# Moving part of the weight-ring low-half subtraction from the Pool engine to the Vector engine around the gate-matrix phase

A Trainium2 kernel in raw Bass, reviewed for correctness before it was run.

## The reference

~~~python
import math
import jax, jax.numpy as jnp
from jax import lax
import numpy as np
D_MODEL = 2048
BATCH = 1
SEQ = 256
DEPTH = 1
HEAD_DIM = 128
N_MIX_HEADS = D_MODEL // HEAD_DIM
NSA_HEADS = N_MIX_HEADS // 2
NSA_KV_GROUPS = 2
NSA_HPG = NSA_HEADS // NSA_KV_GROUPS
NSA_CMP_STRIDE = 16
NSA_CMP_LEN = 2 * NSA_CMP_STRIDE
NSA_SEL_BLOCK = 64
NSA_TOPN = 16
NSA_WINDOW = 512
NSA_FORCE_BONUS = 1.0e4
MOBA_HEADS = N_MIX_HEADS - NSA_HEADS
MOBA_BLOCK = 256
MOBA_TOPK = 3
Q_BLK = 64
MEM_LEN = 256
XA_HEADS = 4
XA_DIM = 128
PEER_HEADS = 8
PEER_NKEYS = 128
PEER_NEXPERTS = PEER_NKEYS * PEER_NKEYS
PEER_QDIM = 256
PEER_TOPK = 16
PEER_TOK_BLK = 128
DN_ALPHA = (2 * DEPTH) ** 0.25
DN_BETA = (8 * DEPTH) ** -0.25
LN_EPS = 1e-5
NSA_Q_COLS = NSA_HEADS * HEAD_DIM
NSA_KV_COLS = NSA_KV_GROUPS * HEAD_DIM
NSA_GATE_COLS = NSA_HEADS * 3
MOBA_COLS = MOBA_HEADS * HEAD_DIM
IN_SPLITS = [NSA_Q_COLS] + [NSA_KV_COLS] * 6 + [NSA_GATE_COLS] + [MOBA_COLS] * 3
IN_COLS = sum(IN_SPLITS)
kernel_name = 'nsa_moba_peer_deepnorm_hybrid'
def _alibi_slopes():
    s = 2.0 ** (-8.0 * (np.arange(N_MIX_HEADS) + 1) / N_MIX_HEADS)
    s = s.astype(np.float32)
    return (jnp.asarray(s[0::2]).reshape(NSA_KV_GROUPS, NSA_HPG), jnp.asarray(s[1::2]))
def _layernorm(x, g, b):
    xf = x.astype(jnp.float32)
    mu = xf.mean(-1, keepdims=True)
    var = jnp.square(xf - mu).mean(-1, keepdims=True)
    return ((xf - mu) * lax.rsqrt(var + LN_EPS) * g.astype(jnp.float32) + b.astype(jnp.float32)).astype(x.dtype)
def _masked_softmax(s, mask):
    s = jnp.where(mask, s, -jnp.inf)
    m = jnp.max(s, -1, keepdims=True)
    m = jnp.where(jnp.isfinite(m), m, 0.0)
    e = jnp.where(mask, jnp.exp(s - m), 0.0)
    d = e.sum(-1, keepdims=True)
    return e / jnp.where(d > 0, d, 1.0)
def _gather_blocks(kb, idx):
    return jax.vmap(jax.vmap(lambda t, i: t[i]))(kb, idx)
def _compress(raw, pe, w1, w2):
    B, S, G, dk = raw.shape
    c = raw.reshape(B, S // NSA_CMP_STRIDE, NSA_CMP_STRIDE, G, dk)
    blocks = jnp.concatenate([c[:, :-1], c[:, 1:]], axis=2) + pe[:, None, :]
    hid = jax.nn.gelu(jnp.einsum('bnlgd,lde->bnge', blocks, w1))
    return jnp.einsum('bnge,ef->bgnf', hid, w2)
def _cmp_to_sel(p, n_sel):
    r = NSA_SEL_BLOCK // NSA_CMP_STRIDE
    nc = p.shape[-1]
    total = r * n_sel + 1
    pp = jnp.pad(p, [(0, 0)] * (p.ndim - 1) + [(1, total - nc - 1)])
    return pp[..., :r * n_sel].reshape(*p.shape[:-1], n_sel, r).sum(-1) + pp[..., r::r]
def _hybrid_mixer(x, w_in, pe_k, w1_k, w2_k, pe_v, w1_v, w2_v, w_out):
    B, S, _ = x.shape
    dt = x.dtype
    f32 = jnp.float32
    s_pad = -(-S // MOBA_BLOCK) * MOBA_BLOCK
    xp = jnp.pad(x, ((0, 0), (0, s_pad - S), (0, 0)))
    n_cmp = s_pad // NSA_CMP_STRIDE - 1
    n_sel = s_pad // NSA_SEL_BLOCK
    n_mb = s_pad // MOBA_BLOCK
    top_n = min(NSA_TOPN, n_sel)
    top_m = min(MOBA_TOPK, n_mb)
    G, HG, dk = NSA_KV_GROUPS, NSA_HPG, HEAD_DIM
    scale = HEAD_DIM ** -0.5
    slope_n, slope_m = _alibi_slopes()
    proj = jnp.einsum('bsd,de->bse', xp, w_in)
    nq, kc, vc, ks, vs, kw, vw, gl, mq, mk, mv = jnp.split(proj, list(np.cumsum(IN_SPLITS)[:-1]), axis=-1)
    nq = nq.reshape(B, s_pad, G, HG, dk).transpose(0, 2, 3, 1, 4) * scale
    kc = _compress(kc.reshape(B, s_pad, G, dk), pe_k, w1_k, w2_k)
    vc = _compress(vc.reshape(B, s_pad, G, dk), pe_v, w1_v, w2_v)
    cmp_end = jnp.arange(n_cmp) * NSA_CMP_STRIDE + (NSA_CMP_LEN - 1)
    heads_g = lambda a: a.reshape(B, s_pad, G, dk).transpose(0, 2, 1, 3)
    ks_blk = heads_g(ks).reshape(B, G, n_sel, NSA_SEL_BLOCK, dk)
    vs_blk = heads_g(vs).reshape(B, G, n_sel, NSA_SEL_BLOCK, dk)
    wpad = ((0, 0), (0, 0), (NSA_WINDOW, 0), (0, 0))
    kw = jnp.pad(heads_g(kw), wpad)
    vw = jnp.pad(heads_g(vw), wpad)
    gates = jax.nn.sigmoid(gl.astype(f32)).reshape(B, s_pad, NSA_HEADS, 3)
    heads_m = lambda a: a.reshape(B, s_pad, MOBA_HEADS, HEAD_DIM).transpose(0, 2, 1, 3)
    mq = heads_m(mq) * scale
    mk = heads_m(mk)
    mv = heads_m(mv)
    mk_blk = mk.reshape(B, MOBA_HEADS, n_mb, MOBA_BLOCK, HEAD_DIM)
    mv_blk = mv.reshape(B, MOBA_HEADS, n_mb, MOBA_BLOCK, HEAD_DIM)
    k_mean = mk_blk.mean(axis=3)
    def chunk(c):
        q0 = c * Q_BLK
        t = q0 + jnp.arange(Q_BLK)
        q = lax.dynamic_slice_in_dim(nq, q0, Q_BLK, axis=3)
        dist_c = (t[:, None] - cmp_end[None, :]).astype(f32)
        s_c = jnp.einsum('bghqd,bgnd->bghqn', q, kc).astype(f32) - slope_n[:, :, None, None] * dist_c
        p_c = _masked_softmax(s_c, cmp_end[None, :] <= t[:, None])
        o_c = jnp.einsum('bghqn,bgnd->bghqd', p_c.astype(dt), vc)
        imp = _cmp_to_sel(p_c.sum(axis=2), n_sel)
        j = jnp.arange(n_sel)[None, :]
        cur = (t // NSA_SEL_BLOCK)[:, None]
        forced = (j == 0) | (j == cur) | (j == cur - 1)
        sel_score = jnp.where(j * NSA_SEL_BLOCK <= t[:, None], imp + jnp.where(forced, NSA_FORCE_BONUS, 0.0), -jnp.inf)
        _, sel_idx = lax.top_k(sel_score, top_n)
        k_g = _gather_blocks(ks_blk, sel_idx)
        v_g = _gather_blocks(vs_blk, sel_idx)
        pos_s = sel_idx[..., None] * NSA_SEL_BLOCK + jnp.arange(NSA_SEL_BLOCK)
        dist_s = (t[None, None, :, None, None] - pos_s)[:, :, None]
        s_s = jnp.einsum('bghqd,bgqnkd->bghqnk', q, k_g).astype(f32) - slope_n[:, :, None, None, None] * dist_s.astype(f32)
        n_keys = top_n * NSA_SEL_BLOCK
        p_s = _masked_softmax(s_s.reshape(B, G, HG, Q_BLK, n_keys), (dist_s >= 0).reshape(B, G, 1, Q_BLK, n_keys))
        o_s = jnp.einsum('bghqk,bgqkd->bghqd', p_s.astype(dt), v_g.reshape(B, G, Q_BLK, n_keys, dk))
        k_w = lax.dynamic_slice_in_dim(kw, q0, NSA_WINDOW + Q_BLK, axis=2)
        v_w = lax.dynamic_slice_in_dim(vw, q0, NSA_WINDOW + Q_BLK, axis=2)
        pos_w = q0 - NSA_WINDOW + jnp.arange(NSA_WINDOW + Q_BLK)
        dist_w = t[:, None] - pos_w[None, :]
        m_w = (dist_w >= 0) & (dist_w < NSA_WINDOW) & (pos_w[None, :] >= 0)
        s_w = jnp.einsum('bghqd,bgkd->bghqk', q, k_w).astype(f32) - slope_n[:, :, None, None] * dist_w.astype(f32)
        p_w = _masked_softmax(s_w, m_w)
        o_w = jnp.einsum('bghqk,bgkd->bghqd', p_w.astype(dt), v_w)
        g = lax.dynamic_slice_in_dim(gates, q0, Q_BLK, axis=1).reshape(B, Q_BLK, G, HG, 3).transpose(0, 2, 3, 1, 4)
        o_nsa = (g[..., 0:1] * o_c + g[..., 1:2] * o_s + g[..., 2:3] * o_w).astype(dt)
        o_nsa = o_nsa.transpose(0, 3, 1, 2, 4).reshape(B, Q_BLK, NSA_Q_COLS)
        qm = lax.dynamic_slice_in_dim(mq, q0, Q_BLK, axis=2)
        cb = q0 // MOBA_BLOCK
        past = jnp.arange(n_mb) < cb
        gate = jnp.where(past, jnp.einsum('bhqd,bhnd->bhqn', qm, k_mean).astype(f32), -jnp.inf)
        _, bidx = lax.top_k(gate, top_m)
        valid = bidx < cb
        km_g = _gather_blocks(mk_blk, bidx)
        vm_g = _gather_blocks(mv_blk, bidx)
        pos_p = bidx[..., None] * MOBA_BLOCK + jnp.arange(MOBA_BLOCK)
        dist_p = (t[:, None, None] - pos_p).astype(f32)
        s_p = jnp.einsum('bhqd,bhqnkd->bhqnk', qm, km_g).astype(f32) - slope_m[:, None, None, None] * dist_p
        n_past = top_m * MOBA_BLOCK
        m_p = jnp.broadcast_to(valid[..., None], s_p.shape).reshape(B, MOBA_HEADS, Q_BLK, n_past)
        k_cur = lax.dynamic_slice_in_dim(mk, cb * MOBA_BLOCK, MOBA_BLOCK, axis=2)
        v_cur = lax.dynamic_slice_in_dim(mv, cb * MOBA_BLOCK, MOBA_BLOCK, axis=2)
        pos_c = cb * MOBA_BLOCK + jnp.arange(MOBA_BLOCK)
        dist_cur = t[:, None] - pos_c[None, :]
        s_cur = jnp.einsum('bhqd,bhkd->bhqk', qm, k_cur).astype(f32) - slope_m[:, None, None] * dist_cur.astype(f32)
        m_cur = jnp.broadcast_to(dist_cur >= 0, s_cur.shape)
        p_m = _masked_softmax(jnp.concatenate([s_p.reshape(B, MOBA_HEADS, Q_BLK, n_past), s_cur], -1),
                              jnp.concatenate([m_p, m_cur], -1)).astype(dt)
        o_m = (jnp.einsum('bhqk,bhqkd->bhqd', p_m[..., :n_past], vm_g.reshape(B, MOBA_HEADS, Q_BLK, n_past, HEAD_DIM))
               + jnp.einsum('bhqk,bhkd->bhqd', p_m[..., n_past:], v_cur))
        o_m = o_m.transpose(0, 2, 1, 3).reshape(B, Q_BLK, MOBA_COLS)
        return jnp.concatenate([o_nsa, o_m], axis=-1)
    out = lax.map(chunk, jnp.arange(s_pad // Q_BLK))
    out = out.transpose(1, 0, 2, 3).reshape(B, s_pad, NSA_Q_COLS + MOBA_COLS)[:, :S]
    return jnp.einsum('bse,ed->bsd', out, w_out)
def _memory_xattn(h, mem, w_q, w_kv, w_o):
    B, S, _ = h.shape
    M = mem.shape[1]
    q = jnp.einsum('bsd,de->bse', h, w_q).reshape(B, S, XA_HEADS, XA_DIM) * XA_DIM ** -0.5
    kv = jnp.einsum('bmd,de->bme', mem, w_kv).reshape(B, M, 2, XA_HEADS, XA_DIM)
    s = jnp.einsum('bshd,bmhd->bhsm', q, kv[:, :, 0]).astype(jnp.float32)
    p = jax.nn.softmax(s, axis=-1).astype(h.dtype)
    o = jnp.einsum('bhsm,bmhd->bshd', p, kv[:, :, 1]).reshape(B, S, XA_HEADS * XA_DIM)
    return jnp.einsum('bse,ed->bsd', o, w_o)
def _peer(h, w_q, sub_keys, exp_u, exp_v):
    B, S, D = h.shape
    dt = h.dtype
    T = B * S
    K = PEER_TOPK
    def block(xb):
        tb = xb.shape[0]
        q = jnp.einsum('td,de->te', xb, w_q).reshape(tb, PEER_HEADS, 2, PEER_QDIM // 2)
        s = jnp.einsum('thcd,hckd->thck', q, sub_keys).astype(jnp.float32)
        sv, si = lax.top_k(s, K)
        cand = (sv[:, :, 0, :, None] + sv[:, :, 1, None, :]).reshape(tb, PEER_HEADS, K * K)
        cidx = (si[:, :, 0, :, None] * PEER_NKEYS + si[:, :, 1, None, :]).reshape(tb, PEER_HEADS, K * K)
        top_v, top_j = lax.top_k(cand, K)
        eidx = jnp.take_along_axis(cidx, top_j, axis=-1)
        gw = jax.nn.softmax(top_v, axis=-1)
        u = exp_u[eidx]
        v = exp_v[eidx]
        a = jax.nn.gelu(jnp.einsum('td,thkd->thk', xb, u).astype(jnp.float32))
        return jnp.einsum('thk,thkd->td', (gw * a).astype(dt), v)
    out = lax.map(block, h.reshape(T // PEER_TOK_BLK, PEER_TOK_BLK, D))
    return out.reshape(B, S, D)
def setup_inputs(seed: int = 0) -> dict:
    key = jax.random.key(seed)
    ks = jax.random.split(key, 24)
    nrm = lambda k, shape, s: jax.random.normal(k, shape, jnp.float32) * s
    L = DEPTH
    return {
        'x': nrm(ks[0], (BATCH, SEQ, D_MODEL), 1.0),
        'mem': nrm(ks[1], (BATCH, MEM_LEN, D_MODEL), 1.0),
        'w_in': nrm(ks[2], (L, D_MODEL, IN_COLS), D_MODEL ** -0.5),
        'cmp_pe_k': nrm(ks[3], (L, NSA_CMP_LEN, HEAD_DIM), 0.1),
        'cmp_w1_k': nrm(ks[4], (L, NSA_CMP_LEN, HEAD_DIM, HEAD_DIM), (NSA_CMP_LEN * HEAD_DIM) ** -0.5),
        'cmp_w2_k': nrm(ks[5], (L, HEAD_DIM, HEAD_DIM), HEAD_DIM ** -0.5),
        'cmp_pe_v': nrm(ks[6], (L, NSA_CMP_LEN, HEAD_DIM), 0.1),
        'cmp_w1_v': nrm(ks[7], (L, NSA_CMP_LEN, HEAD_DIM, HEAD_DIM), (NSA_CMP_LEN * HEAD_DIM) ** -0.5),
        'cmp_w2_v': nrm(ks[8], (L, HEAD_DIM, HEAD_DIM), HEAD_DIM ** -0.5),
        'w_out': nrm(ks[9], (L, NSA_Q_COLS + MOBA_COLS, D_MODEL), DN_BETA * (NSA_Q_COLS + MOBA_COLS) ** -0.5),
        'ln1_g': 1.0 + nrm(ks[10], (L, D_MODEL), 0.01),
        'ln1_b': nrm(ks[11], (L, D_MODEL), 0.01),
        'xa_wq': nrm(ks[12], (L, D_MODEL, XA_HEADS * XA_DIM), D_MODEL ** -0.5),
        'xa_wkv': nrm(ks[13], (L, D_MODEL, 2 * XA_HEADS * XA_DIM), D_MODEL ** -0.5),
        'xa_wo': nrm(ks[14], (L, XA_HEADS * XA_DIM, D_MODEL), DN_BETA * (XA_HEADS * XA_DIM) ** -0.5),
        'ln2_g': 1.0 + nrm(ks[15], (L, D_MODEL), 0.01),
        'ln2_b': nrm(ks[16], (L, D_MODEL), 0.01),
        'peer_wq': nrm(ks[17], (L, D_MODEL, PEER_HEADS * PEER_QDIM), D_MODEL ** -0.5),
        'peer_subkeys': nrm(ks[18], (L, PEER_HEADS, 2, PEER_NKEYS, PEER_QDIM // 2), (PEER_QDIM // 2) ** -0.5),
        'peer_u': nrm(ks[19], (L, PEER_NEXPERTS, D_MODEL), D_MODEL ** -0.5),
        'peer_v': nrm(ks[20], (L, PEER_NEXPERTS, D_MODEL), DN_BETA),
        'ln3_g': 1.0 + nrm(ks[21], (L, D_MODEL), 0.01),
        'ln3_b': nrm(ks[22], (L, D_MODEL), 0.01),
    }
def reference(x, mem, w_in, cmp_pe_k, cmp_w1_k, cmp_w2_k, cmp_pe_v, cmp_w1_v, cmp_w2_v, w_out,
              ln1_g, ln1_b, xa_wq, xa_wkv, xa_wo, ln2_g, ln2_b,
              peer_wq, peer_subkeys, peer_u, peer_v, ln3_g, ln3_b):
    h = x
    for l in range(DEPTH):
        mix = _hybrid_mixer(h, w_in[l], cmp_pe_k[l], cmp_w1_k[l], cmp_w2_k[l],
                            cmp_pe_v[l], cmp_w1_v[l], cmp_w2_v[l], w_out[l])
        h = _layernorm(DN_ALPHA * h + mix, ln1_g[l], ln1_b[l])
        h = _layernorm(DN_ALPHA * h + _memory_xattn(h, mem, xa_wq[l], xa_wkv[l], xa_wo[l]), ln2_g[l], ln2_b[l])
        h = _layernorm(DN_ALPHA * h + _peer(h, peer_wq[l], peer_subkeys[l], peer_u[l], peer_v[l]), ln3_g[l], ln3_b[l])
    return h
_drawn_inputs = setup_inputs
def setup_inputs(seed=0):
    import zlib
    import numpy as np
    out = dict(_drawn_inputs(seed))
    spreads = {}
    factors = {'cmp_pe_k': 7.832, 'ln3_g': 5.529, 'ln3_b': 5.651}
    for name, (base, spread) in spreads.items():
        noise = np.random.default_rng([zlib.crc32(name.encode()), seed]).standard_normal(out[name].shape)
        drawn = base * np.exp(spread * noise) if base else spread * noise
        out[name] = __import__('jax').numpy.asarray(drawn.astype(out[name].dtype))
    for name, factor in factors.items():
        out[name] = (out[name] * factor).astype(out[name].dtype)
    return out
~~~

## The kernel before

This version passed the check below.

Parts that the change does not touch are left out, as marked.

~~~python
from contextlib import ExitStack
import concourse.bass as bass
from concourse import mybir
F32 = mybir.dt.float32
F32R = mybir.dt.float32r
U32 = mybir.dt.uint32
ALU = mybir.AluOpType
ACT = mybir.ActivationFunctionType
AX_X = mybir.AxisListType.X
P = 128
T = 256
TT = T // P
D = 2048
KO = D // P
NQ = D // 512
HD = 128
NSA_H, MOBA_H, GROUPS = 8, 8, 2
CMP_STRIDE, CMP_LEN = 16, 32
N_CMP = T // CMP_STRIDE - 1
XA_H = 4
PEER_H, NKEYS, TOPK = 8, 128, 16
SCALE = float(HD) ** -0.5
ALPHA = 2.0 ** 0.25
EPS = 1e-5
MASKED = -1.0e30
TAKEN = -3.0e38
SLOPES = [2.0 ** (-(i + 1) / 2.0) for i in range(16)]
S_KC = 0
S_W1K = 8
S_NQ = 10
S_W1V = 18
S_GATE = 20
S_V = 21
S_MQK = 33
S_WOUT = 49
S_XK = 65
S_XV = 69
S_XQ = 73
S_XO = 77
S_PQ = 81
EARLY_G = 4
S_U0 = 97
S_V0 = S_U0 + 8 * EARLY_G
S_PEER = S_V0 + 8 * EARLY_G
GROUPS_P = 16
LATE_G = GROUPS_P - EARLY_G
PER_G = 16
N_SLOTS = S_PEER + LATE_G * PER_G
R = 4
AHEAD = R - 1
N_NQ, N_GATE, N_MQK, N_XK, N_XQ, N_PQ, N_U = 8, 16, 17, 33, 37, 41, 57
B_KS, B_KW, B_NQ, B_MQ = 0, 2, 4, 12
A_X = 4
A_MIX = A_X + 4
A_MEM = A_MIX + 4
A_H1 = A_MEM + 8
A_XO = A_H1 + XA_H
A_H2 = A_XO + 8
UNITS = 24
DEEP = 3
QUAD = 4
STAGE_T = 16
SQ = STAGE_T // QUAD
N_STAGE = T // STAGE_T
LAPS = 2
LAP_Q = T // QUAD // LAPS
WHILE_LOADING = 4
CHOICE_S = 8 * EARLY_G - 4 * LAPS - WHILE_LOADING
# ... lines 69 to 76 left out
def build(nc, a):
    with ExitStack() as ctx:
        def sb(name, shape, dt=F32, c=ctx):
            return c.enter_context(nc.sbuf_tensor(name, shape, dt))
        def sem(name):
            return ctx.enter_context(nc.semaphore(name))
        bank = [ctx.enter_context(nc.psum_tensor(f"bank{i}", [P, 512], F32)) for i in range(8)]
# ... lines 84 to 91 left out
        rstd = sb("rstd", [P, TT])
        with ExitStack() as c0:
            act_raw = sb("act_raw", [P, KO, T], c=c0)
        with ExitStack() as c0:
            CW = T + 16
# ... lines 97 to 101 left out
            w2 = sb("w2", [P, 2, P], F32, c0)
        with ExitStack() as c0:
            heads = sb("heads", [P, KO, T], c=c0)
        hres = sb("hres", [P, TT, D])
        with ExitStack() as c1:
            qkT = sb("qkT", [P, 28, T], c=c1)
            vN = sb("vN", [P, TT, 1536], c=c1)
# ... lines 109 to 122 left out
            rr = sb("rr", [P, DEEP, 2], c=c1)
            with ExitStack() as c2:
                blocks = sb("blocks", [P, CMP_LEN, 32], c=c2)
            with ExitStack() as c2:
                hid_m = sb("hid_m", [P, NSA_H, P], F32, c2)
            with ExitStack() as c2:
                z = sb("z", [P, DEEP, 384], c=c2)
            gateT = pcT
        with ExitStack() as c1:
            gb = sb("gb", [P, 2, D], c=c1)
            mem_raw = sb("mem_raw", [P, KO, T], c=c1)
# ... lines 134 to 139 left out
            xr = sb("xr", [P, XA_H, 2], c=c1)
        with ExitStack() as c2:
            early = sb("early", [P, 8 * EARLY_G, T], c=c2)
            with ExitStack() as c3:
                idxT = sb("idxT", [P, 3, T], c=c3)
                iota_row = sb("iota_row", [P, P], c=c3)
                with ExitStack() as c4:
                    pq = sb("pq", [P, 16, T], c=c4)
                    sv = sb("sv", [P, 16, TOPK], c=c4)
# ... lines 149 to 155 left out
                    gsum = sb("gsum", [P, TT, PEER_H], c=c4)
                with ExitStack() as c4:
                    oh1 = sb("oh1", [P, 2, QUAD, P], c=c4)
                    oh2 = sb("oh2", [P, 2, QUAD, P], c=c4)
                    stage = sb("stage", [P, 2, P, STAGE_T], c=c4)
            with ExitStack() as c3:
                w_hi = sb("w_hi", [P, 8, T], F32R, c3)
                w_lo = sb("w_lo", [P, 8, T], F32R, c3)
                gbuf = sb("gbuf", [P, 2, N_STAGE, 4, STAGE_T], F32, c3)
                ga = sb("ga", [P, 2, T], c=c3)
                wt = sb("wt", [P, 2, T], c=c3)
        with ExitStack() as c2:
            before_keys = sb("before_keys", [P, 16, T], c=c2)
            subk = sb("subk", [P, 16, P], c=c2)
            sc = sb("sc", [P, 16, P], c=c2)
        with ExitStack() as c2:
            gb3 = sb("gb3", [P, 2, D], c=c2)
        SQUARES = [P, PEER_H, TOPK, TOPK]
# ... lines 174 to 240 left out
        pick_ready = sem("pick_ready")
        idx_psum = sem("idx_psum")
        idx_out = sem("idx_out")
        oh1_ready = sem("oh1_ready")
        oh2_ready = sem("oh2_ready")
        g_mm = sem("g_mm")
        g_out = sem("g_out")
        stage_out = [sem(f"stage_out{i}") for i in range(2)]
        g_landed = [sem(f"g_landed{i}") for i in range(2)]
        w_mul = sem("w_mul")
        w_high = sem("w_high")
        w_ready = sem("w_ready")
        stored = sem("stored")
        gdram = nc.dram_tensor("gate_matrix", (P, N_STAGE, P, STAGE_T), F32, kind="Internal").ap()
        block = ctx.enter_context(nc.Block())
        @block.sync
        def _(sp):
            for s in range(R):
                k = slice(4 * s, 4 * s + 4)
                sp.dma_start(act_raw[:, k, :], a["xT"][:, k, :]).then_inc(x_landed[s], 16)
                sp.dma_start(ring_raw[:, s, :], a["stream"][s]).then_inc(landed[s], 16)
            rounds = (N_SLOTS - R) // R
            with sp.Fori(0, rounds) as i:
                for r in range(R):
                    sp.wait_ge(lo_ready, i * R + (r + 1))
                    sp.dma_start(ring_raw[:, r, :], a["stream"][i * R + (R + r)]).then_inc(landed[r], 16)
            for s in range(R + rounds * R, N_SLOTS):
                sp.wait_ge(lo_ready, s - R + 1)
                sp.dma_start(ring_raw[:, s % R, :], a["stream"][s]).then_inc(landed[s % R], 16)
            for j in range(NQ):
                sp.wait_ge(ln_ready, 16 + 2 * (j + 1))
                cols = slice(j * 512, (j + 1) * 512)
                sp.dma_start(a["out"].rearrange("(t p) d -> p t d", p=P)[:, :, cols], hres[:, :, cols]).then_inc(stored, 16)
            sp.wait_ge(stored, 16 * NQ)
        @block.gpsimd
        def _(pool):
            st = Steps(pool, pool_step)
            st.done(pool.memset(ident[:], 0.0))
            st.done(pool.iota(dist[:, 0:P], [[1, P]], base=0, channel_multiplier=-1, allow_small_or_imprecise_dtypes=True))
            st.done(pool.iota(dist[:, P:384], [[1, T]], base=-P, channel_multiplier=-1, allow_small_or_imprecise_dtypes=True))
            st.done(pool.iota(distc[:], [[-P, TT], [0, NSA_H], [CMP_STRIDE, 16]], base=CMP_LEN - 1, channel_multiplier=-1,
                              allow_small_or_imprecise_dtypes=True))
            st.done(pool.memset(maskc[:], 1.0))
            st.settle()
            st.done(pool.affine_select(out=ident[:], in_=ident[:], compare_op=ALU.not_equal, fill=1.0, base=0,
                                       pattern=[[-1, P]], channel_multiplier=1))
            st.done(pool.affine_select(out=dist[:, 0:P], in_=dist[:, 0:P], compare_op=ALU.is_ge, fill=MASKED, base=0,
                                       pattern=[[-1, P]], channel_multiplier=1))
            st.done(pool.affine_select(out=dist[:, P:384], in_=dist[:, P:384], compare_op=ALU.is_ge, fill=MASKED, base=P,
                                       pattern=[[-1, T]], channel_multiplier=1))
            for ap, fill in ((distc, MASKED), (maskc, 0.0)):
                st.done(pool.affine_select(out=ap[:], in_=ap[:], compare_op=ALU.is_ge, fill=fill, base=-(CMP_LEN - 1),
                                           pattern=[[P, TT], [0, NSA_H], [-CMP_STRIDE, 16]], channel_multiplier=1))
            st.settle()
            for h in range(NSA_H):
                pool.tensor_scalar(distc[:, :, h, :], distc[:, :, h, :], SLOPES[2 * h], None, ALU.mult).then_inc(consts, 1)
            pool.wait_ge(act_lo, A_X)
            pool.dma_start(pe_raw[:], a["peT"]).then_inc(const_landed, 16)
            pool.dma_start(w2[:], a["w2"]).then_inc(const_landed, 16)
            for u in range(UNITS):
                pool.wait_ge(r_ready, u + 1)
                for t, (c0, c1) in enumerate(((0, P), (P, 384))):
                    pool.tensor_scalar(z[:, u % DEEP, c0:c1], z[:, u % DEEP, c0:c1], rr[:, u % DEEP, t:t + 1], None,
                                       ALU.mult).then_inc(p_ready, 1)
            pool.wait_ge(act_lo, A_MIX)
            pool.dma_start(hres[:], a["x"]).then_inc(res_landed, 16)
            pool.dma_start(mem_raw[:], a["memT"]).then_inc(mem_landed, 16)
            for k in range(2):
                if k:
                    pool.wait_ge(ln_ready, 8)
                for j, name in enumerate((f"ln{k + 1}_g", f"ln{k + 1}_b")):
                    pool.dma_start(gb[:, j, :], a[name].partition_broadcast(P)).then_inc(gb_landed, 16)
            pool.wait_ge(ln_ready, 16)
            pool.dma_start(subk[:], a["subkT"]).then_inc(subk_landed, 16)
            pool.iota(iota_row[:], [[1, P]], base=0, channel_multiplier=0, allow_small_or_imprecise_dtypes=True).then_inc(consts, 1)
            pool.wait_ge(lo_ready, S_U0 + AHEAD)
            def low_instead(s, lap):
                pool.wait_ge(hi_ready, lap + (s + 1))
                pool.tensor_tensor(ring_lo[:, s % R, :], ring_raw[:, s % R, :], ring_hi[:, s % R, :].bitcast(F32),
                                   ALU.subtract).then_inc(lo_ready, 1)
            with pool.Fori(0, 2 * EARLY_G - 1) as i:
                for k in range(4):
                    low_instead(S_U0 + AHEAD + k, i * 4)
            for b in range(2):
                pool.wait_ge(stage_out[b], 16 * (N_STAGE // 2))
            def load_gates(first_key, b):
                pool.dma_start(gbuf[:, b], gdram[:, :, bass.ds(first_key, 4), :]).then_inc(g_landed[b], 16)
            for b in range(2):
                load_gates(4 * b, b)
            for k in range(4):
                low_instead(S_V0 + AHEAD - 4 + k, 0)
            with pool.Fori(1, GROUPS_P) as g:
                for b in range(2):
                    pool.wait_ge(w_mul, g * 8 + (4 * b - 4))
                    load_gates(g * 8 + 4 * b, b)
            for j, name in enumerate(("ln3_g", "ln3_b")):
                pool.dma_start(gb3[:, j, :], a[name].partition_broadcast(P)).then_inc(gb_landed, 16)
        @block.tensor
        def _(pe):
            PASSES = ((0, 0), (0, 1), (1, 0))
            ring = (ring_hi, ring_lo)
            act = (actT_hi, actT_lo)
            def block_slot(s, n, lap=None, fresh=None, tiles=(0, KO)):
                if tiles[0] == 0:
                    pe.wait_ge(lo_ready, s + 1 if lap is None else lap + (s + 1))
                for k in range(*tiles):
                    if fresh and k % 4 == 0:
                        pe.wait_ge(act_lo, fresh[k // 4])
                    for i, (w, x) in enumerate(PASSES):
                        last = pe.matmul(bank[n % 2][:, 0:T], ring[w][:, s % R, k * P:(k + 1) * P], act[x][:, k, :],
                                         start=(k == 0 and i == 0), stop=(k == KO - 1 and i == 2))
                if tiles[1] == KO:
                    last.then_inc(slots_done, 1)
            def row_slot(s, q, nq, outs, fresh=None):
                r = s % R
                pe.wait_ge(lo_ready, s + 1)
                if fresh:
                    pe.wait_ge(act_lo, fresh)
                for t in range(TT):
                    for j in range(4):
                        k = 4 * q + j
                        for n, (x, w) in enumerate(PASSES):
                            last = pe.matmul(outs[t][:, :], act[x][:, k, t * P:(t + 1) * P],
                                             ring[w][:, r, j * 512:(j + 1) * 512],
                                             start=(q == 0 and j == 0 and n == 0),
                                             stop=(q == nq - 1 and j == 3 and n == 2))
                last.then_inc(slots_done, 1)
            def pair(m):
                return bank[2 + 2 * (m % 2)], bank[3 + 2 * (m % 2)]
            for n in range(8):
                if n >= 2:
                    pe.wait_ge(tb_out, n - 1)
                block_slot(S_KC + n, n, fresh=(1, 2, 3, 4) if n == 0 else None)
            def compress(kv):
                out = bank[6 + kv]
                pe.wait_ge(blocks_lo, kv + 1)
                for half in range(2):
                    s = (S_W1K, S_W1V)[kv] + half
                    pe.wait_ge(lo_ready, s + 1)
                    for j in range(16):
                        l = 16 * half + j
                        w = [ring[i][:, s % R, j * P:(j + 1) * P] for i in range(2)]
                        pe.matmul(out[:, 0:64], w[0], blocks_hl[:, l].rearrange("p c n -> p (c n)"), start=(l == 0),
                                  stop=(l == CMP_LEN - 1), skip_group_check=True)
                        last = pe.matmul(out[:, 0:32], w[1], blocks_hl[:, l, 0, :], start=False, stop=(l == CMP_LEN - 1),
                                         skip_group_check=True)
                    last.then_inc(slots_done, 1)
            compress(0)
            for b in range(NSA_H):
                pe.wait_ge(tb_out, N_NQ + b - 1)
                block_slot(S_NQ + b, N_NQ + b)
            pe.wait_ge(const_landed, 32)
            pe.wait_ge(hid_ready, 1)
            pe.matmul(bank[6][:, 128:160], w2[:, 0, :], hidT[:, 0, :], start=True, stop=True).then_inc(kc_psum, 1)
            compress(1)
            pe.wait_ge(tb_out, N_GATE - 1)
            block_slot(S_GATE, N_GATE)
            for q in range(4):
                row_slot(S_V + q, q, 4, pair(0))
            pe.wait_ge(tb_out, N_GATE + 1)
            pe.wait_ge(hid_ready, 2)
            for t in range(TT):
                last = pe.transpose(bank[7][:, t * P:(t + 1) * P], gateT[:, t * P:(t + 1) * P], ident[:])
            last.then_inc(gate_psum, 1)
            pe.wait_ge(kc_ready, 1)
            for t in range(TT):
                for h in range(NSA_H):
                    g = h // (NSA_H // GROUPS)
                    c = (t * NSA_H + h) * 16
                    last = pe.matmul(bank[6][:, c:c + 16], qkT[:, B_NQ + h, t * P:(t + 1) * P], kcT[:, 16 * g:16 * g + 16],
                                     start=True, stop=True)
# ... lines 412 to 552 left out
            pe.wait_ge(key_out, 4)
            with pe.Fori(0, CHOICE_S // 4 - 1) as i:
                for k in range(4):
                    pe.wait_ge(tb_out, i * 4 + (N_U + k - 1))
                    block_slot(S_U0 + k, N_U + k, lap=i * 4)
            for k in range(CHOICE_S - 4, CHOICE_S - 1):
                pe.wait_ge(tb_out, N_U + k - 1)
                block_slot(S_U0 + k, N_U + k)
            for t in range(TT):
                pe.wait_ge(pick_ready, t + 1)
                for c in range(3):
                    last = pe.transpose(bank[2 + t][:, c * P:(c + 1) * P], pick[:, t, c].rearrange("p h k -> p (h k)"), ident[:])
                last.then_inc(idx_psum, 1)
            pe.wait_ge(tb_out, N_U + CHOICE_S - 2)
            block_slot(S_U0 + CHOICE_S - 1, N_U + CHOICE_S - 1)
            pe.sem_inc(g_mm, 2)
            with pe.Fori(0, LAPS) as i:
                for q in range(LAP_Q):
                    n = i * LAP_Q + q
# ... lines 572 to 577 left out
                    last.then_inc(g_mm, 1)
                    k = CHOICE_S + q // 8
                    if q % 8 == 0:
                        pe.wait_ge(tb_out, i * 4 + (N_U + k - 1))
                    block_slot(S_U0 + k, N_U + k, lap=i * 4, tiles=(2 * (q % 8), 2 * (q % 8) + 2))
            for k in range(8 * EARLY_G - WHILE_LOADING, 8 * EARLY_G):
                pe.wait_ge(tb_out, N_U + k - 1)
                block_slot(S_U0 + k, N_U + k)
            w_part = (w_hi, w_lo)
            def weigh_experts(g, s, lap, chunk0, m0):
                for j in range(NQ):
                    outs = pair(j)
                    pe.wait_ge(dve_nb, g * 8 + (m0 + 2 * (j - 1)))
                    for half in range(2):
# ... lines 592 to 602 left out
                        last.then_inc(slots_done, 1)
            with pe.Fori(0, EARLY_G) as g:
                weigh_experts(g, S_V0, 8, 0, 16)
            with pe.Fori(0, LATE_G) as g:
                for c in range(8):
                    pe.wait_ge(tb_out, g * 8 + (N_U + 8 * EARLY_G + c - 1))
                    block_slot(S_PEER + c, N_U + c, lap=g * PER_G)
                weigh_experts(g, S_PEER + 8, PER_G, 8 * EARLY_G, 16 + 8 * EARLY_G)
        @block.scalar
        def _(act):
# ... lines 613 to 777 left out
            def early_activation(s, n, e, lap):
                high(s + AHEAD, lap)
                act.wait_ge(slots_done, lap + (s + 1))
                act.activation(early[:, e, :], bank[n % 2][:, 0:T], ACT.Gelu_apprx_tanh).then_inc(tb_out, 1)
            with act.Fori(0, CHOICE_S // 4 - 1) as i:
                for k in range(4):
                    early_activation(S_U0 + k, N_U + k, i * 4 + k, i * 4)
            for k in range(CHOICE_S - 4, CHOICE_S):
                early_activation(S_U0 + k, N_U + k, k, 0)
                if k == CHOICE_S - 4:
                    for t in range(TT):
                        act.wait_ge(tv_ready, t + 1)
                        act.activation(pick[:, t, 2], tv[:, t], ACT.Exp).then_inc(te_done, 1)
                if k == CHOICE_S - 2:
                    for t in range(TT):
                        act.wait_ge(idx_psum, t + 1)
                        act.copy(idxT[:, :, t * P:(t + 1) * P],
                                 bank[2 + t][:, 0:384].rearrange("p (c t) -> p c t", c=3)).then_inc(idx_out, 1)
            act.sem_inc(g_out, 4)
            for i in range(LAPS):
                for q in range(LAP_Q):
                    n = i * LAP_Q + q
# ... lines 800 to 809 left out
                    if q % 8 == 7:
                        k = CHOICE_S + 4 * i + q // 8
                        early_activation(S_U0 + k, N_U + k, k, 0)
            for k in range(8 * EARLY_G - WHILE_LOADING, 8 * EARLY_G):
                early_activation(S_U0 + k, N_U + k, k, 0)
            with act.Fori(0, EARLY_G) as g:
                for j in range(8):
                    high(S_V0 + j + AHEAD, g * 8)
            def experts(g, last):
                for j in range(PER_G):
# ... lines 820 to 822 left out
                    if j < 8:
                        act.wait_ge(slots_done, g * PER_G + (s0 + 1))
                        act.wait_ge(w_mul, g * 8 + (8 * EARLY_G + j - 1))
                        act.activation(ga[:, j % 2, :], bank[(N_U + j) % 2][:, 0:T], ACT.Gelu_apprx_tanh).then_inc(tb_out, 1)
            with act.Fori(0, LATE_G - 1) as g:
                experts(g, False)
            experts(LATE_G - 1, True)
            deviation(3)
        @block.vector
        def _(dve):
            st = Steps(dve, dve_step)
            def low(s, lap=None):
                r = s % R
                dve.wait_ge(hi_ready, s + 1 if lap is None else lap + (s + 1))
# ... lines 837 to 840 left out
            for k in range(4):
# ... lines 842 to 844 left out
                if k < AHEAD:
                    low(k)
            dve.wait_ge(act_lo, A_X)
            st.done(dve.memset(cmpT[:, :, T:], 0.0))
            for s in range(4):
                low(s + AHEAD)
            def blocks_sum(kv):
                dve.wait_ge(const_landed, 32)
# ... lines 853 to 869 left out
            for s in range(4, S_W1K):
                low(s + AHEAD)
            blocks_low(0)
            for s in range(S_W1K, S_NQ):
                low(s + AHEAD)
            hidden_sum(0)
            blocks_sum(1)
            blocks_low(1)
            for s in range(S_NQ, S_GATE):
                low(s + AHEAD)
                if s == S_NQ:
                    dve.wait_ge(blocks_lo, 2)
# ... lines 882 to 889 left out
            for s in range(S_GATE, S_V + 5):
                low(s + AHEAD)
            dve.wait_ge(gate_exp, 1)
            gflat = gates[:].rearrange("p t h b -> p (t h b)")
# ... lines 894 to 906 left out
            dve.tensor_tensor(thn(zc), thn(zc), wide(mc), ALU.subtract).then_inc(zc_ready, 1)
            low(S_V + 5 + AHEAD)
            dve.wait_ge(ec_ready, 1)
            st.done(dve.tensor_tensor(thn(pc), thn(pc), thn(maskc), ALU.mult))
# ... lines 911 to 922 left out
            for s in range(S_V + 6, S_MQK):
                low(s + AHEAD)
            units = causal_units()
            def biased(u):
# ... lines 927 to 949 left out
            def moba_blocks(upto):
                nonlocal done
                while done < min(upto, 2 * MOBA_H):
                    low(S_MQK + done + AHEAD)
                    done += 1
            moba_blocks(2)
# ... lines 956 to 1012 left out
            for j in range(NQ):
                for q in range(4):
                    s = S_WOUT + 4 * j + q
                    low(s + AHEAD)
                    if j == NQ - 1:
                        k = slice(4 * q, 4 * q + 4)
# ... lines 1019 to 1022 left out
                add_rows(s, 2 + 2 * ((3 + j) % 2), j, ALPHA, 2 * (j + 1), True)
            norm(gb, 1, [lambda: low(S_XK + AHEAD), lambda: low(S_XK + 1 + AHEAD)])
            for s in range(S_XK + 2, S_XV):
                low(s + AHEAD)
            for q in range(4):
                low(S_XV + q + AHEAD)
                residual_low(q, A_MEM)
            for s in range(S_XQ, S_XO):
                low(s + AHEAD)
            for h in range(XA_H):
                dve.wait_ge(xs_ready, h + 1)
# ... lines 1034 to 1046 left out
            for j in range(NQ):
                s = S_XO + j
                low(s + AHEAD)
                dve.wait_ge(slots_done, s + 1)
                add_rows(s, 2 + 2 * (j % 2), j, ALPHA, 8 + 2 * (j + 1), True)
            norm(gb, 2)
            for q in range(4):
                residual_low(q, A_XO)
            for b in range(16):
                low(S_PQ + b + AHEAD)
            def best16(n, values, top, index):
                for b in range(n):
                    st.done(dve.max(top(b, 0), values(b)))
                st.settle()
                for b in range(n):
                    st.done(dve.max_index(index(b, 0), top(b, 0), values(b)))
                for b in range(n):
                    st.done(dve.match_replace(values(b), top(b, 0), values(b), TAKEN))
                st.settle()
                for b in range(n):
                    st.done(dve.max(top(b, 1), values(b)))
                st.settle()
                for b in range(n):
                    st.done(dve.max_index(index(b, 1), top(b, 1), values(b)))
                st.settle()
            for t in range(TT):
                dve.wait_ge(key_psum, 2)
                dve.wait_ge(key_out, 4)
                best16(16, lambda b: sc[:, b, :] if t else bank[4 + b // 4][:, (b % 4) * P:(b % 4 + 1) * P],
                       lambda b, i: sv[:, b, 8 * i:8 * i + 8], lambda b, i: si[:, b, 8 * i:8 * i + 8])
                st.done(dve.tensor_copy(sif[:], si[:]))
                halves = sv[:].rearrange("p (h c) k -> p h c k", c=2)
                st.done(dve.tensor_tensor(cand, halves[:, :, 0, :].unsqueeze(3).broadcast_to(SQUARES),
                                          halves[:, :, 1, :].unsqueeze(2).broadcast_to(SQUARES), ALU.add))
                st.settle()
                pairs = lambda h: cand[:, h].rearrange("p i j -> p (i j)")
                best16(PEER_H, pairs,
                       lambda h, i: tv[:, t, h, 8 * i:8 * i + 8], lambda h, i: tj[:, h, 8 * i:8 * i + 8])
                st.done(dve.tensor_copy(gsum[:, t], tv[:, t, :, 0]))
                st.done(dve.tensor_scalar(tji[:, 0], tj[:], 4, None, ALU.logical_shift_right))
                st.done(dve.tensor_scalar(tji[:, 1], tj[:], TOPK - 1, None, ALU.bitwise_and))
                st.settle()
                st.done(dve.tensor_copy(tjf[:], tji[:]))
                spread = lambda ap: ap.unsqueeze(2).broadcast_to([P, PEER_H, TOPK])
                dve.tensor_tensor(tv[:, t], tv[:, t], spread(gsum[:, t]), ALU.subtract).then_inc(tv_ready, 1)
                st.settle()
                indices = sif[:].rearrange("p (h c) k -> p h c k", c=2)
                count = iota_row[:, 0:TOPK].unsqueeze(1).unsqueeze(1).broadcast_to(SQUARES)
                dve.wait_ge(consts, NSA_H + 1)
                for c in range(2):
                    st.done(dve.tensor_tensor(hot, tjf[:, c].unsqueeze(3).broadcast_to(SQUARES), count, ALU.is_equal))
                    st.settle()
                    st.done(dve.tensor_tensor(hot, hot, indices[:, :, c, :].unsqueeze(2).broadcast_to(SQUARES), ALU.mult))
                    st.settle()
                    st.done(dve.tensor_reduce(pick[:, t, c].rearrange("p h k -> p (h k)"),
                                              hot.rearrange("p h i j -> p (h i) j"), AX_X, ALU.add))
                    st.settle()
            dve.wait_ge(te_done, TT)
            for t in range(TT):
                st.done(dve.tensor_reduce(gsum[:, t], pick[:, t, 2], AX_X, ALU.add))
            st.settle()
            st.done(dve.reciprocal(gsum[:], gsum[:]))
            st.settle()
            for t in range(TT):
                dve.tensor_tensor(pick[:, t, 2], pick[:, t, 2], spread(gsum[:, t]), ALU.mult).then_inc(pick_ready, 1)
            dve.wait_ge(ht_done, 16)
            for t in range(TT):
                st.done(dve.tensor_scalar(hres[:, t, :], hres[:, t, :], ALPHA, None, ALU.mult))
            dve.wait_ge(idx_out, 2)
            with dve.Fori(0, LAPS) as i:
                for q in range(LAP_Q):
                    n = i * LAP_Q + q
                    dve.wait_ge(g_mm, n + 1)
                    for j in range(QUAD):
                        tok = n * QUAD + j
                        ins = dve.tensor_scalar(oh1[:, q % 2, j, :], iota_row[:], idxT[:, 0, bass.ds(tok, 1)],
                                                idxT[:, 2, bass.ds(tok, 1)], ALU.is_equal, ALU.mult)
                    ins.then_inc(oh1_ready, 1)
                    dve.tensor_tensor(oh2[:, q % 2], iota_row[:].unsqueeze(1).broadcast_to([P, QUAD, P]),
                                      idxT[:, 1, bass.ds(n * QUAD, QUAD)].unsqueeze(2).broadcast_to([P, QUAD, P]),
                                      ALU.is_equal).then_inc(oh2_ready, 1)
            st.settle()
            for b in range(2):
                dve.wait_ge(stage_out[b], 16 * (N_STAGE // 2))
            def gated(src, g, c, chunk0):
                if c % 4 == 0:
                    dve.wait_ge(g_landed[c // 4], g * 16 + (16 + 2 * chunk0))
                staged = lambda ap: ap.rearrange("p (s t) -> p s t", s=N_STAGE)
                dve.tensor_tensor(staged(wt[:, c % 2, :]), staged(src), gbuf[:, c // 4, :, c % 4, :], ALU.mult).then_inc(w_mul, 1)
                dve.wait_ge(w_mul, g * 8 + (chunk0 + c + 1))
                dve.tensor_copy(w_hi[:, c, :], wt[:, c % 2, :]).then_inc(w_high, 1)
                dve.wait_ge(w_high, g * 8 + (chunk0 + c + 1))
                part((w_hi[:, c, :], w_lo[:, c, :]), wt[:, c % 2, :]).then_inc(w_ready, 1)
            def add_experts(g, s, lap, j, nb0, stat=False):
                dve.wait_ge(slots_done, g * lap + (s + 1))
                dve.wait_ge(dve_nb, g * 8 + (nb0 + 2 * j - 6))
                add_rows(s, 2 + 2 * (j % 2), j, 1.0, nb0 + 8 * g + 2 * (j + 1) if stat else None, stat)
            for g in range(EARLY_G):
                for j in range(8):
                    s = S_V0 + 8 * g + j
                    if g == 0 and j == 0:
                        for c in range(4):
                            gated(early[:, c, :], 0, c, 0)
                    if j == 0:
                        dve.wait_ge(tb_out, N_U + 8 * (g + 1))
                        if g:
                            dve.wait_ge(slots_done, s)
                        for c in range(4, 8):
                            gated(early[:, 8 * g + c, :], 0, c, 8 * g)
                    if g == 0 and j == 0:
                        dve.wait_ge(lo_ready, S_V0 + AHEAD)
                    low(s + AHEAD)
                    if j == 7 and g + 1 < EARLY_G:
                        dve.wait_ge(slots_done, s)
                        dve.wait_ge(tb_out, N_U + 8 * (g + 2))
                        for c in range(4):
                            gated(early[:, 8 * (g + 1) + c, :], 0, c, 8 * (g + 1))
                    if j % 2:
                        add_experts(0, s, 0, j // 2, 16 + 8 * g)
            def experts(g, last):
                for j in range(PER_G):
                    s0 = S_PEER + j
                    if not (last and j + AHEAD >= PER_G):
                        low(s0 + AHEAD, g * PER_G)
                    if j < 8:
                        dve.wait_ge(tb_out, g * 8 + (N_U + 8 * EARLY_G + j + 1))
                        gated(ga[:, j % 2, :], g, j, 8 * EARLY_G)
                    elif j % 2:
                        add_experts(g, s0, PER_G, (j - 8) // 2, 16 + 8 * EARLY_G, last)
            with dve.Fori(0, LATE_G - 1) as g:
                experts(g, False)
            experts(LATE_G - 1, True)
            norm(gb3, 3)
HT_BANKS = ((6, 7), (2, 3))
def causal_units():
    units = []
    for h in range(NSA_H):
        g = h // (NSA_H // GROUPS)
        units.append((B_NQ + h, B_KS + g, h, g * HD))
        units.append((B_NQ + h, B_KW + g, h, 256 + g * HD))
        units.append((B_MQ + 2 * h, B_MQ + 2 * h + 1, NSA_H + h, 512 + h * HD))
    return units
def lay_out(x):
    import numpy as np
    f = {k: np.asarray(v) for k, v in x.items()}
    def columns(w):
        n = w.shape[1] // P
        return w.reshape(KO, P, n, P).transpose(2, 1, 0, 3).reshape(n, P, KO * P)
    def rows(w):
        q, n = w.shape[0] // 512, w.shape[1] // 512
        return w.reshape(q, 4, P, n, 512).transpose(3, 0, 2, 1, 4).reshape(n * q, P, 2048)
    w = f["w_in"][0]
    c = dict(zip(("nq", "kc", "vc", "ks", "vs", "kw", "vw", "gl", "mq", "mk", "mv"),
                 np.split(w, np.cumsum([1024] + [256] * 6 + [24, 1024, 1024]), axis=1)))
    stream = np.zeros((N_SLOTS, P, 2048), np.float32)
    stream[S_KC:S_W1K] = columns(np.concatenate([c[n] for n in ("kc", "vc", "ks", "kw")], axis=1))
    stream[S_NQ:S_W1V] = columns(c["nq"])
    stream[S_GATE].reshape(P, KO, P)[:, :, 0:24] = c["gl"].reshape(KO, P, 24).transpose(1, 0, 2)
    stream[S_V:S_MQK] = rows(np.concatenate([c["vs"], c["vw"], c["mv"]], axis=1))
    stream[S_MQK:S_WOUT:2] = columns(c["mq"])
    stream[S_MQK + 1:S_WOUT:2] = columns(c["mk"])
    for s, n in ((S_W1K, "cmp_w1_k"), (S_W1V, "cmp_w1_v")):
# ... lines 1209 to 1213 left out
    stream[S_XO:S_PQ] = rows(f["xa_wo"][0])
    stream[S_PQ:S_U0] = columns(f["peer_wq"][0])
    u = f["peer_u"][0].reshape(GROUPS_P, 8, P, KO, P).transpose(0, 1, 4, 3, 2).reshape(GROUPS_P, 8, P, 2048)
    v = f["peer_v"][0].reshape(GROUPS_P, 2, 4, P, NQ, 512).transpose(0, 4, 1, 3, 2, 5).reshape(GROUPS_P, 8, P, 2048)
    stream[S_U0:S_V0] = u[:EARLY_G].reshape(-1, P, 2048)
    stream[S_V0:S_PEER] = v[:EARLY_G].reshape(-1, P, 2048)
    peer = stream[S_PEER:].reshape(LATE_G, PER_G, P, 2048)
    peer[:, 0:8] = u[EARLY_G:]
    peer[:, 8:16] = v[EARLY_G:]
    pe = np.ascontiguousarray(np.stack([f["cmp_pe_k"][0].T, f["cmp_pe_v"][0].T], axis=1))
    turned = lambda z: np.ascontiguousarray(z[0].T.reshape(KO, P, T).transpose(1, 0, 2))
# ... lines 1225 to 1234 left out
def kernel(**inputs):
# ... lines 1236 to 1239 left out
    aps = {n: nc.dram_tensor(f"in_{n}", v.shape, F32, kind="ExternalInput").ap() for n, v in arrays.items()}
    aps["out"] = nc.dram_tensor("out", (T, D), F32, kind="ExternalOutput").ap()
# ... lines 1242 to 1245 left out
~~~

## The change

The Pool engine was computing the low halves of all the early expert slots, and the last four only after the staged gate matrix had been stored and its first reload issued. The change stops Pool at the slots that run while the Vector engine is busy choosing experts. The Vector engine then makes the low halves of the remaining early slots between its one-hot builds, one every eight quads, and finishes the last five after the loop. Pool is then free to reload the gates, and the low halves for the first value slots no longer wait behind that reload.

~~~diff
--- before.py
+++ after.py
@@ -317,19 +317,19 @@
             def low_instead(s, lap):
                 pool.wait_ge(hi_ready, lap + (s + 1))
                 pool.tensor_tensor(ring_lo[:, s % R, :], ring_raw[:, s % R, :], ring_hi[:, s % R, :].bitcast(F32),
                                    ALU.subtract).then_inc(lo_ready, 1)
-            with pool.Fori(0, 2 * EARLY_G - 1) as i:
+            with pool.Fori(0, (CHOICE_S - 4) // 4) as i:
                 for k in range(4):
                     low_instead(S_U0 + AHEAD + k, i * 4)
+            for k in range(CHOICE_S - 4, CHOICE_S - 1):
+                low_instead(S_U0 + AHEAD + k, 0)
             for b in range(2):
                 pool.wait_ge(stage_out[b], 16 * (N_STAGE // 2))
             def load_gates(first_key, b):
                 pool.dma_start(gbuf[:, b], gdram[:, :, bass.ds(first_key, 4), :]).then_inc(g_landed[b], 16)
             for b in range(2):
                 load_gates(4 * b, b)
-            for k in range(4):
-                low_instead(S_V0 + AHEAD - 4 + k, 0)
             with pool.Fori(1, GROUPS_P) as g:
                 for b in range(2):
                     pool.wait_ge(w_mul, g * 8 + (4 * b - 4))
                     load_gates(g * 8 + 4 * b, b)
@@ -1124,8 +1124,12 @@
                     ins.then_inc(oh1_ready, 1)
                     dve.tensor_tensor(oh2[:, q % 2], iota_row[:].unsqueeze(1).broadcast_to([P, QUAD, P]),
                                       idxT[:, 1, bass.ds(n * QUAD, QUAD)].unsqueeze(2).broadcast_to([P, QUAD, P]),
                                       ALU.is_equal).then_inc(oh2_ready, 1)
+                    if q % 8 == 3:
+                        low(S_U0 + CHOICE_S + AHEAD - 1 + q // 8, i * 4)
+            for k in range(CHOICE_S + AHEAD - 1 + 4 * LAPS, 8 * EARLY_G + AHEAD):
+                low(S_U0 + k)
             st.settle()
             for b in range(2):
                 dve.wait_ge(stage_out[b], 16 * (N_STAGE // 2))
             def gated(src, g, c, chunk0):
~~~

## The check

The check is the build for the chip, then a run in the instruction-level simulator with its race detector on. The run must end, and the outputs must be finite and agree with the reference within bounds. The ways it can end:

A. it passes
B. a data race: two accesses to the same memory (SBUF, PSUM or DRAM) that nothing orders, a PSUM bank conflict among them
C. a semaphore race: a wait that different increments can meet, or an increment or clear that is not ordered with a wait and can change what the wait sees
D. deadlock or hang: instructions wait on each other for ever, whether the build finds the cycle, the simulator stops, or the run times out
E. NaN or inf turns up in an output or on the way
F. wrong values: finite, but they differ from the reference by more than the check allows
G. a read of memory that was never written or still holds another tile's data, or an access out of bounds
H. the build refuses the kernel: no space, an operand or instruction that the hardware rules do not allow, or a check of the builder such as low-precision accumulation
I. the chip stops the program with an error

## The review, before the run

Numbers used: `S_U0` = 97, `S_V0` = 129, `CHOICE_S` = 20, `AHEAD` = 3, `R` = 4, `LAPS` = 2, `LAP_Q` = 32. Slots below are counted from `S_U0`.

**Coverage of slots.** Pool's new loop makes 4 trips of 4, slots 3..18. The tail `range(16, 19)` makes 19..21. The Vector loop calls `low(S_U0 + 22 + q // 8, i * 4)` at q = 3, 11, 19, 27, which gives 22..25 and then 26..29. The tail `range(30, 35)` makes 30..34. Before the change Pool made 3..34. Every slot is made once, and the total of `lo_ready` is unchanged. The laps are multiples of 4, so `s % R` stays right.

**Ring reuse.** `low(22)` waits `hi_ready` ≥ `S_U0`+23. That comes from `high(22)`, inside `early_activation` for slot 19. ACT has by then waited `slots_done` for slot 18, the previous user of that place in `ring_lo`. The same holds for the later slots.

**Deadlock.** PE needs slot 22 at q = 16, and Vector makes it at q = 3. It needs slot 23 at q = 24, made at q = 11, and slot 24 at n = 32, made at n = 19. `high(23)` is in ACT's step q = 7, and Vector asks for it at q = 11. `high(26)` is in ACT's step n = 31, and Vector asks for it at n = 35. In the tail, `high(31..34)` follow PE's slots 27..30, whose low halves are already made or come earlier in the same tail. No cycle was found.

**Gate reload.** Pool still waits on both `stage_out` semaphores before `load_gates`. `gbuf` therefore overwrites the old region under the same guard as before. Vector's own `stage_out` waits still follow its tail.

**Arithmetic and layout.** The same raw-minus-high subtraction fills the same tile. Values should not change if the order is kept.

**Two engines on one counter.** `lo_ready` is a plain count, and every consumer reads it as "all slots below this are ready". PE waits `lo_ready` ≥ s + 1. SP waits `s - R + 1` before it overwrites `ring_raw`. That holds only if the increments come in slot order.

Earlier handovers state this order. Pool starts with `pool.wait_ge(lo_ready, S_U0 + AHEAD)`. Vector resumes with `dve.wait_ge(lo_ready, S_V0 + AHEAD)`. The latter remains at its old place, where Vector has itself made the preceding slots. The handover is now at slot 22, and no wait on `lo_ready` stands before that call.

An implied order would have to come through the other waits:
- At q = 3 Vector has waited `g_mm` ≥ 4. PE added 2 after slot 19, so this means quads 0 and 1 are done.
- Between those two quads PE began slot 20, so it saw `lo_ready` ≥ `S_U0`+21. That covers Pool's work up to slot 20.
- PE first waits for slot 21 at q = 8, after that step's `g_mm` increment. Only a `g_mm` value of 12 would carry it back to Vector.
- `hi_ready` ≥ `S_U0`+23 comes from ACT, which depends on slot 18's completion and the raw load. The raw load needs only slot 18's low half.
- `idx_out`, `te_done` and `pick_ready` carry nothing from Pool's slot 21.

So Pool's increment for slot 21 and Vector's for slot 22 are unordered. If Pool is late, Vector's increment takes `lo_ready` to `S_U0`+22. PE would then read `ring_lo[:, 2, :]` for slot 21 (118 % 4) before Pool wrote it. SP could also load slot 25 over `ring_raw[:, 2, :]` while Pool reads it.

In likely timing Pool finishes first, since `high(21)` comes long before quad 1. Values would then be right, but a detector that follows ordering sees a wait that either increment can meet. The cure would be `dve.wait_ge(lo_ready, S_U0 + CHOICE_S + AHEAD - 1)` before the first `low` in the loop.

The place that deserves least trust is the first `low` in the Vector quad loop.

Chances: A 12%, B 7%, C 75%, D 2%, E 0.5%, F 1%, G 1%, H 1%, I 0.5%.

Forecast: C

## The result

The version failed with a semaphore race.

~~~text
SemaphoreRace: DVE (I-9418) increments semaphore 105:lo_ready from 119 to 120 and is not ordered after SP (I-11827)'s wait for it >= 119, which can be met by Pool (I-265) (incremented it to 119) and also by this update: on hardware the wait may pass after either.
~~~

## The repair

A later version passed the same check. Against the failing version:

~~~diff
--- before.py
+++ after.py
@@ -1107,18 +1107,19 @@
             st.settle()
             st.done(dve.reciprocal(gsum[:], gsum[:]))
             st.settle()
             for t in range(TT):
                 dve.tensor_tensor(pick[:, t, 2], pick[:, t, 2], spread(gsum[:, t]), ALU.mult).then_inc(pick_ready, 1)
             dve.wait_ge(ht_done, 16)
             for t in range(TT):
                 st.done(dve.tensor_scalar(hres[:, t, :], hres[:, t, :], ALPHA, None, ALU.mult))
             dve.wait_ge(idx_out, 2)
+            dve.wait_ge(lo_ready, S_U0 + CHOICE_S + AHEAD - 1)
             with dve.Fori(0, LAPS) as i:
                 for q in range(LAP_Q):
                     n = i * LAP_Q + q
                     dve.wait_ge(g_mm, n + 1)
                     for j in range(QUAD):
                         tok = n * QUAD + j
                         ins = dve.tensor_scalar(oh1[:, q % 2, j, :], iota_row[:], idxT[:, 0, bass.ds(tok, 1)],
                                                 idxT[:, 2, bass.ds(tok, 1)], ALU.is_equal, ALU.mult)
                     ins.then_inc(oh1_ready, 1)
~~~

## Why

**The fault.** `lo_ready` is one plain count, increased by two engines. Every consumer reads "count ≥ s + 1" as "the low halves of all slots up to s exist". That holds only if the increments arrive in slot order, so each change of producer needs an ordering.

**The numbers.** `S_U0` = 97, `CHOICE_S` = 20, `AHEAD` = 3, `R` = 4.

- Pool's tail `for k in range(CHOICE_S - 4, CHOICE_S - 1)` ends with k = 18. That is slot 97 + 3 + 18 = 118, whose increment is meant to take the count to 119. The message says so: Pool "incremented it to 119".
- Vector's first call in the quad loop is `low(S_U0 + CHOICE_S + AHEAD - 1 + q // 8, i * 4)` at q = 3, i = 0. That is slot 119, so its increment takes the count to 120. This is the "from 119 to 120" of the message.
- SP's `sp.wait_ge(lo_ready, i * R + (r + 1))` equals 119 at i = 29, r = 2. It guards the load of slot 122 into `ring_raw[:, 2, :]`, the place Pool reads for slot 118.

**Why nothing orders the two increments.**

- `dve.wait_ge(g_mm, n + 1)` at n = 3 asks for 4. PE added 2 up front, so quads 0 and 1 are done. Between them PE passed its wait for slot 117, which is `lo_ready` ≥ 118. That says nothing of slot 118.
- `hi_ready` ≥ 120 comes from ACT. ACT needs slot 119 loaded, and that load waits only for `lo_ready` ≥ 116.
- `idx_out` shows that ACT has passed `high` of slot 118, since that call stands earlier in ACT's order. It does not show that Pool has done its subtraction.

None of these puts SP's wait for 119, or Pool's increment to 119, before Vector's increment. With Pool at 118, Vector's increment would make 119. SP could then load slot 122 over data Pool has still to read. PE, waiting for 119 at q = 8, could read `ring_lo[:, 2, :]` before Pool wrote it.

Vector's next call is at q = 11 and waits for `g_mm` ≥ 12. PE reaches that value only after its own wait for `lo_ready` ≥ 119 at q = 8. In the failing version Vector's first increment could itself meet that wait, so it does not prove Pool's slot 118; the later calls are in order only once the first one is.

**The repair.** Its only line is `dve.wait_ge(lo_ready, S_U0 + CHOICE_S + AHEAD - 1)`, which asks for 119, before the loop. Vector has made no increment since it handed over to Pool at 100, so only Pool's slot 118 can bring the count to 119. Vector's first increment is then always 119 to 120, and any wait for ≥ 119 implies Pool's part is done. This is a cure: it adds the missing order rather than hiding it. It closes no cycle, because Pool's slot 118 needs `high` of that slot, which ACT issues before the `idx_out` copies Vector already waits for. The later version passed.

The rest of the change is kept: the shortened Pool loop, the gate reload and Vector's tail `for k in range(CHOICE_S + AHEAD - 1 + 4 * LAPS, 8 * EARLY_G + AHEAD)`. The later version passed with all of it unchanged.

**Not settled.** The run reports the count going to 119 by Pool and to 120 by Vector, so Pool came first in the simulator. Nothing shown measures how close the race is.

## On a chip

It could do harm: if Pool were late with slot 118, SP could overwrite `ring_raw[:, 2, :]` under it, or PE could multiply by an old `ring_lo[:, 2, :]`, giving wrong values without an error. This rests on the code, and on the Trainium skill's "SBUF — State Buffer" page, by which some Vector instructions can fully block a GpSimd instruction over the shared port pair. In the simulated order Pool came first, so the harm needs a delay that no run shows.

## The review in hindsight

The review forecast C and named the place. The deciding step was to treat `lo_ready` as a count that must grow in slot order, and to look for the guard at each change of producer: "The handover is now at slot 22, and no wait on `lo_ready` stands before that call."

It then tested whether another semaphore supplied the order. The `g_mm` arithmetic stopped at slot 20, and `hi_ready` led back only to slot 18's low half. That closed the implied path with numbers.

The message names SP's wait at 119, which the review gave as its second victim: slot 25 over `ring_raw[:, 2, :]`. Its proposed wait has the same threshold as the repair. It also expected Pool to finish first in likely timing, and in the simulator Pool did; the result shown does not report a comparison of values.

## What to carry to other kernels

When work that increments a shared counter moves from one engine to another, find the new handover point and check that the new producer waits there for the old one's last increment. A guard left at the former handover point does not protect the new one. If another semaphore seems to imply the order, count exactly which increment it proves; here the chain through `g_mm` stopped one slot short.
